# Hybrid layer: stick-breaking attention beside a state-space branch, gated and projected

A Trainium2 kernel in Tile, and a series of changes to it. Each change is traced through the code, then its result is given.

The kernel processes 1,024 prompt tokens and 32 decode tokens through input projections, a state-space branch, an eight-head attention branch, gating, normalisation and an output projection. For attention, `s1_unit` and `decode_s1` form scores on the tensor engine, take two sigmoids of each score into `c` and `be`, and `s1_fin` runs a reversed running product over `c` and multiplies it into `be`. `s3_unit` and `decode_s3` transpose those weights into `wt` tiles and queue the products with the values in `pvq`, a first-in first-out list that holds back `LAG` entries. `pipeline` interleaves the first stage of one unit with the second stage of an earlier one, and `weave` fills gaps with projections. Pools with fixed slot counts and tracked tile dependencies order the engines and the DMA queues.

## The inputs

The reference program's inputs, by name, type and shape:

~~~text
x_prompt: float32 [1, 1024, 1024]
x_sample: float32 [1, 32, 1024]
cache_k: float32 [1, 1, 1024, 8, 64]
cache_v: float32 [1, 1, 1024, 8, 64]
state_ssm_re: float32 [1, 1, 32, 64]
state_ssm_im: float32 [1, 1, 32, 64]
ln_g: float32 [1, 1024]
w_in: float32 [1, 1024, 3072]
ssm_a_re: float32 [1, 32, 64]
ssm_a_im: float32 [1, 32, 64]
ssm_log_dt: float32 [1, 32]
ssm_b_re: float32 [1, 32, 64, 16]
ssm_b_im: float32 [1, 32, 64, 16]
ssm_c_re: float32 [1, 32, 16, 64]
ssm_c_im: float32 [1, 32, 16, 64]
ssm_d: float32 [1, 512]
w_glu: float32 [1, 512, 512]
b_glu: float32 [1, 512]
g_att: float32 [1, 512]
g_ssm: float32 [1, 512]
w_out: float32 [1, 1024, 1024]
final_g: float32 [1024]
~~~

## The kernel

This version passes the check below. Parts that the changes do not touch are left out, as marked.

~~~python
import math
from contextlib import ExitStack
import concourse.bass as bass
import concourse.tile as tile
from concourse import mybir
from concourse._compat import with_exitstack
F32 = mybir.dt.float32
F32R = mybir.dt.float32r
BF = mybir.dt.bfloat16
I32 = mybir.dt.int32
AF = mybir.ActivationFunctionType
OP = mybir.AluOpType
D = 1024
TP = 1024
TS = 32
T = TP + TS
H = 8
KT = D // 128
EPS = 1e-6
TC = [(0, 256), (256, 384), (640, 416)]
NM = 416
NCH = 133
NB = 134
NK = 25
RSS = 52
RSW = 60
LEAD = 1
WARM = 9
SQP = ()
SQD = 0
WL = {1: ((1, slice(0, 1)),), 2: ((0, slice(1, 3)), (1, slice(1, 3))), 4: ((0, slice(3, 8)),), 5: ((1, slice(3, 8)),)}
PREP = [("w", 1, slice(0, 1)), ("x", 1), ("w", 0, slice(1, 3)), ("w", 1, slice(1, 3)), ("x", 2), ("p", 3), ("s", 0), ("x", 3), ("w", 0, slice(3, 5)), ("p", 3), ("x", 4), ("w", 1, slice(3, 5)), ("s", 1), ("p", 4), ("x", 5), ("w", 0, slice(5, 8)), ("s", 2), ("p", 5), ("x", 6), ("w", 1, slice(5, 8)), ("x", 7), ("l", 4), ("l", 5), ("p", 60), ("s", 3), ("s", 4), ("s", 5), ("s", 6), ("s", 7)]
PST = 45
TMB = 2
WDVE = 8
OY = 2000.0
OZ = 3000.0
PUT = 1
WAIT = {'md': (0, 0, 6, 0), 'Tm': (11, 14, 6, 0), 'ud': (1, 1, 0, 4), 'ul': (8, 3, 1, 1), 'yd': (1, 0, 3, 2), 'yj': (5, 0, 1, 3), 'W': (1, 7, 1, 4), 'U': (8, 8, 3, 12), 'b': (2, 1, 1, 1), 'S': (1, 5, 1, 1), 'V': (4, 1, 4, 1), 'glu': (14, 11, 10), 'T': (1, 4, 3, 1), 'y': (17, 10, 16, 20), 'gate': (9, 9, 7, 8)}
MAGIC = 12582912.0
TURN = 6.2831845
NEG = -1e30
CW = 1057
RATIO = (2.15, 1.2, 1.35, 0.9, 1.8, 0.7, 1.55, 0.95)
LAG = 2
NWT = 4
MORE = {274: 2000, 268: -500, 119: -1000, 144: -500, 150: 1000, 206: -1500, 322: 500, 329: -1000, 17: 2000, 15: -500, 151: 1500, 131: 500, 125: -1500, 209: 1000, 118: -1000, 114: 1000, 112: 500, 190: -1500, 194: 500}
GPW = (128, 256, 384, 512, 640, 896, 1024)
ST = 2
DY = 1800.0
WY = 500.0
WSTEP = {(1, 1): 0, (2, 1): 256, (2, 5): 512}
DEC = [(2, 1, 3), (3, 0, 1)]
EARLY = (0,)
ORDER = [f"{n}{m}" for n in "us" for m in range(4)] + [f"g{p}" for p in EARLY] + ["q0", "k0", "v0"]
# ... lines 56 to 61 left out
def hymba_step(ctx, tc, xT, xn, w_in, ln_g, kcT, vc, w_glu, b_glu, w_out, g_att, g_ssm, final_g,
# ... lines 63 to 65 left out
    const = ctx.enter_context(tc.tile_pool(name="const", bufs=1))
    big = ctx.enter_context(tc.tile_pool(name="big", bufs=1))
    wst = ctx.enter_context(tc.tile_pool(name="wst", bufs=2))
    dram = ctx.enter_context(tc.tile_pool(name="dram", bufs=1, space=bass.MemoryType.DRAM))
    psum = ctx.enter_context(tc.tile_pool(name="psum", bufs=1, space=bass.MemoryType.PSUM))
    ctx.enter_context(tc.manual_schedule())
    def pt(tag, n):
        return psum.tile([128, 512], F32, name=tag, tag=tag, bufs=n)
    def p_pj():
        return pt("pj", 2)
    def p_z():
        return pt("z", 2)
    def p_tr():
        return pt("tr", 2)
    def p_pv():
        return pt("pv", 2)
    def act(out, in_, f=AF.Copy, **kw):
        nc.scalar.activation(out, in_, f, **kw)
    def tt(out, a, b, op, eng=None):
        (eng or nc.vector).tensor_tensor(out, a, b, op)
    def ts(out, a, s1, s2, o1, o2=None, eng=None):
        if o2 is None:
            (eng or nc.vector).tensor_scalar(out, a, s1, None, o1)
        else:
            (eng or nc.vector).tensor_scalar(out, a, s1, s2, o1, o2)
    lng = const.tile([128, KT], F32, name="lng")
    xh = big.tile([128, KT, T], F32R, name="xh")
    xl = big.tile([128, KT, T], F32R, name="xl")
    raw_t, hi_t, lo_t = {}, {}, {}
    NWC = 24
    def w_load(ci):
        r = wst.tile([128, KT // 2, 128], F32, name="w_raw")
        nc.scalar.dma_start(r, w_in[ci // 2][:, KT // 2 * (ci % 2):KT // 2 * (ci % 2 + 1)])
        raw_t[ci] = r
    def w_split(ci, eng=None):
        if ci % 2 == 0:
            hi_t[ci // 2] = wst.tile([128, KT, 128], F32R, name="w_hi")
            lo_t[ci // 2] = wst.tile([128, KT, 128], F32R, name="w_lo")
# ... lines 104 to 108 left out
    V, QK, GA = [[ORDER.index(f"{a}{p}") for p in range(4)] for a in ("v", "q", "g")]
    ident = const.tile([128, 128], F32, name="ident")
    identb = const.tile([128, 128], BF, name="identb")
    maskb = const.tile([128, 160], BF, name="maskb")
    ones = const.tile([128, 1], F32, name="ones")
    nc.vector.memset(ones, 1.0)
    mhalf = const.tile([128, 1], F32, name="mhalf")
    nc.vector.memset(mhalf, -0.5)
    gatt = const.tile([128, 4], F32, name="gatt")
    gssm = const.tile([128, 4], F32, name="gssm")
    bglu = const.tile([128, 4], F32, name="bglu")
    rsA = const.tile([128, 9], F32, name="rsA")
    rsS = const.tile([128, 9], F32, name="rsS")
    Q = {}
    def open_pair0():
        p0 = ctx.enter_context(tc.tile_pool(name="p0", bufs=1))
        Q["A"] = p0.tile([128, TP], F32R, name="qA")
        Q["K"] = p0.tile([128, TP], F32R, name="kA")
        qB[0] = p0.tile([128, TP], F32R, name="qB0")
        kB[0] = p0.tile([128, TP], F32R, name="kB0")
        Q["KL"] = p0.tile([128, TP], F32R, name="kLA")
        kL[0] = p0.tile([128, TP], F32R, name="kL0")
        nc.gpsimd.memset(Q["KL"][64:128].bitcast(F32), 0.0)
        nc.gpsimd.memset(kL[0][0:64].bitcast(F32), 0.0)
        vS[0] = p0.tile([128, 8, 128], F32, name="vS0")
        Q["BD"] = p0.tile([128, 4, 64], F32, name="BD")
        nc.gpsimd.memset(Q["BD"], 0.0)
        Q["KS"] = p0.tile([128, 4, TS], F32, name="KS")
        Q["p"] = p0
    qB, kB, kL, vS = {}, {}, {}, {}
    kvst = ctx.enter_context(tc.tile_pool(name="kvst", bufs=2))
    ssm_d = dram.tile([128, 4, T], F32, name="ssm_d")
    att_d = dram.tile([128, 4, T], F32, name="att_d")
    gs_d = dram.tile([128, 4, T], F32, name="gs_d")
    tga_d = dram.tile([128, 4, T], F32, name="tga_d")
    yp_d = dram.tile([T, D], F32, name="yp_d")
    vs_d = dram.tile([TS, 4, 128], F32, name="vs_d")
    def rsqrt(out, src, inv_n, t1, t2):
        g = nc.gpsimd
        ts(t1, src, inv_n, EPS, OP.mult, OP.add, g)
        tt(out, t1, mhalf[:t1.shape[0]].to_broadcast(list(t1.shape)), OP.pow, g)
        tt(t2, out, out, OP.mult, g)
        tt(t2, t2, t1, OP.mult, g)
        ts(t2, t2, -0.5, 1.5, OP.mult, OP.add, g)
        tt(out, out, t2, OP.mult, g)
    def sums(rs, sq):
# ... lines 155 to 157 left out
        for b in range(9):
            n = min(128, T - 128 * b)
            nc.tensor.matmul(pp[:n, b:b + 1], sq[:, 128 * b:128 * b + n], ones,
                             start=True, stop=True)
        nc.vector.tensor_copy(s_[:, 0:8], pp[:, 0:8])
# ... lines 163 to 165 left out
    ss = s2.enter_context(tc.tile_pool(name="ss", bufs=1))
    pin = ss.tile([128, 3, 16], F32, name="pin")
    mds = [dram.tile([256, 128], F32, name=f"md{i}") for i in range(2)]
    zz = ss.tile([128, 128], F32, name="zz", tag="WT")
    nc.vector.memset(zz, 0.0)
    xTr = xT.rearrange("(k p) t -> p k t", p=128)
    rsx = const.tile([128, T], F32, name="rsx")
    xin = tc.tile_pool(name="xin", bufs=1, side="right")
    xp = xin.__enter__()
    def x_split(k, c=slice(0, T)):
        act(xh[:, k, c], xr[k][:, c], scale=lng[:, k:k + 1])
        nc.vector.scalar_tensor_tensor(xl[:, k, c], xr[k][:, c], lng[:, k:k + 1], xh[:, k, c], OP.mult, OP.subtract)
# ... lines 178 to 185 left out
    rsc = const.tile([128, 9], F32, name="rsc")
    rst = const.tile([128, 2, 9], F32, name="rst")
# ... lines 188 to 206 left out
    def blk(b):
        return min(128, T - 128 * b), slice(128 * b, min(T, 128 * b + 128))
    w01 = [ss.tile([128, KT, 128], F32, name="w01", tag="U", bufs=2) for _ in range(2)]
    def w01_load(c, k, eng=None):
        (eng or nc.sync).dma_start(w01[c][:, k], w_in[c][:, k])
    def w01_split(c, k):
        act(hi_t[c][:, k], w01[c][:, k])
        tt(lo_t[c][:, k], w01[c][:, k], hi_t[c][:, k], OP.subtract)
    P = ss.tile([128, 24, 16], F32, name="P")
    PW = ss.tile([128, 2, 16, 9], F32, name="PW")
    n_p = [0]
    def pv():
        n_p[0] += 1
        return P[:, n_p[0] - 1]
    def stt(out, a, sc, b_, o1, o2):
        nc.vector.scalar_tensor_tensor(out, a, sc, b_, o1, o2)
    def exp_(out, x, t1, t2):
# ... lines 224 to 240 left out
        ki = ss.tile([128, 16], I32, name="ki")
# ... lines 242 to 285 left out
    def some(n):
        for _ in range(n):
            next(pa, None)
    xr = [xp.tile([128, T], F32, name=f"xr{k}") for k in range(KT)]
    for c in range(2):
        hi_t[c] = wst.tile([128, KT, 128], F32R, name="w_hi")
        lo_t[c] = wst.tile([128, KT, 128], F32R, name="w_lo")
# ... lines 293 to 308 left out
    cst = ss.tile([128, 160], F32, name="cst", tag="V", bufs=2)
# ... lines 310 to 334 left out
    def spawn(g):
        tasks.append([0, g])
# ... lines 337 to 348 left out
    def p_c():
        n_b[0] += 1
        return p_pv() if n_b[0] % 3 == 2 else p_pj()
    def after(f, m):
        if m >= 0:
            yield f"{f}{m}"
    n_b = [0]
    later = []
    def run_later():
        for f in list(later):
            f[0] -= 1
            if f[0] <= 0:
                later.remove(f)
                f[1]()
# ... lines 363 to 380 left out
    def proj_first(evacs, banks):
# ... lines 382 to 404 left out
        for c in range(2):
            hi_t.pop(c), lo_t.pop(c)
    def put(dst, src):
        later.append([PUT, lambda: nc.sync.dma_start(dst, src)])
    def scaled(i, t0, n, ps, st):
        o = st.tile([128, NM], F32, name="kv_out")
        tt(o[:, :n], ps[:, :n], rsx[:, t0:t0 + n], OP.mult)
        return o
    def flush():
        while later:
            run_later()
    def split_q(p, st):
        def evac(i, t0, n, ps):
            m = min(n, TP - t0)
            c = slice(t0, t0 + m)
            qo = scaled(i, t0, n, ps, st)
            qa, qb = Q["A"], qB[p % 2]
            act(qa[0:64, c], qo[0:64, :m])
            act(qb[64:128, c], qo[64:128, :m])
            tt(qa[64:128, c], qo[0:64, :m], qa[0:64, c], OP.subtract)
            tt(qb[0:64, c], qo[64:128, :m], qb[64:128, c], OP.subtract)
            if m < n:
                for hh in range(2):
                    r = slice(64 * hh, 64 * hh + 64)
                    act(Q["BD"][r, p, 32 * hh:32 * hh + 32], qo[r, m:n])
        return evac
    def split_k(p, st):
        def evac(i, t0, n, ps):
            m = min(n, TP - t0)
            c = slice(t0, t0 + m)
            ko = scaled(i, t0, n, ps, st)
            put(kT_out[p * 128:(p + 1) * 128, t0:t0 + n], ko[:, :n])
            ka, kb, kl = Q["K"], kB[p % 2], kL[p % 2]
            act(ka[0:64, c], ko[0:64, :m])
            act(kb[64:128, c], ko[64:128, :m])
            tt(Q["KL"][0:64, c], ko[0:64, :m], ka[0:64, c], OP.subtract)
            tt(kl[64:128, c], ko[64:128, :m], kb[64:128, c], OP.subtract)
            act(ka[64:128, c], ko[0:64, :m])
            act(kb[0:64, c], ko[64:128, :m])
            if m < n:
                act(Q["KS"][:, p], ko[:, m:n])
        return evac
    def split_v(p, st):
        def evac(i, t0, n, ps):
            vo = scaled(i, t0, n, ps, st)
            put(vT_out[p * 128:(p + 1) * 128, t0:t0 + n], vo[:, :n])
            def fin():
                m = min(n, TP - t0)
                nb = m // 128
                pp = p_tr()
                for b in range(nb):
                    nc.tensor.transpose(pp[:, b * 128:(b + 1) * 128], vo[:, b * 128:(b + 1) * 128], ident)
                if m < n:
                    nc.tensor.transpose(pp[0:TS, nb * 128:(nb + 1) * 128], vo[:, m:n], ident)
                b0 = t0 // 128
                act(vS[p % 2][:, b0:b0 + nb], pp[:, :nb * 128].rearrange("p (b c) -> p b c", b=nb))
                if m < n:
                    e = pp[0:TS, nb * 128:(nb + 1) * 128]
                    vn = st.tile([128, NM], F32, name="kv_out")
                    act(vn[0:TS, 0:128], e)
                    put(vs_d[:, p], vn[0:TS, 0:128])
            later.append([5, fin])
        return evac
    def silu(i, t0, n, ps, st, dst):
        zo = scaled(i, t0, n, ps, st)
        sg = st.tile([128, NM], F32, name="kv_out")
        act(sg[:, :n], zo[:, :n], AF.Sigmoid)
        tt(sg[:, :n], sg[:, :n], zo[:, :n], OP.mult)
        put(dst[:, t0:t0 + n], sg[:, :n])
    def ga_evac(p, st):
        def evac(i, t0, n, ps):
            silu(i, t0, n, ps, st, tga_d[:, p])
        return evac
    def drain(g):
        for _ in g:
            pass
    with ExitStack() as s1:
        Y1 = {}
        def open_y1():
# ... lines 484 to 486 left out
            y1 = s1.enter_context(tc.tile_pool(name="y1", bufs=1, side="right"))
            Y1["y"] = y1.tile([128, 4, T], F32, name="y_nat")
            Y1["p"] = y1
            done.add("open")
        h0t = ss.tile([128, 2, 16], F32, name="h0t")
        nc.sync.dma_start(h0t, h0)
        bm = ss.tile([128, 2, 16, 16], F32, name="bm", tag="Y")
        nc.sync.dma_start(bm, bmat)
        dst = ss.tile([128, 32], F32, name="dst")
        nc.sync.dma_start(dst, dsk)
        kidx = ss.tile([128, NK], F32, name="kidx")
        nc.sync.dma_start(kidx, consts_in[:, 288:288 + NK])
        gp = nc.gpsimd
        hpi = ss.tile([128, 1], F32, name="hpi")
        nc.vector.memset(hpi, math.pi / 2)
        def sincos(s_out, c_out, u, t1):
            act(s_out, u, AF.Sin, scale=TURN)
            stt(t1, u, -1.0, u, OP.mult, OP.min)
            act(c_out, t1, AF.Sin, scale=TURN, bias=hpi)
        def cms(ore, oim, ar, ai, br, bi, t, eng=None, conj=False):
            for o, a, b, c, d, f in ((ore, ar, br, ai, bi, conj), (oim, ar, bi, ai, br, not conj)):
                tt(o, a, b, OP.mult, eng)
# ... lines 509 to 513 left out
        def cm(*a):
            for _ in cms(*a):
                pass
        def cmw(out, a, s, b, t):
# ... lines 518 to 523 left out
            yield
        def cmr(out, a, b, t, conj=False):
            r = [a[:, i:i + 1].to_broadcast(list(b.shape)) for i in range(2)]
            tt(t, r[1], b[:, ::-1], OP.mult)
# ... lines 528 to 533 left out
        bb = ss.tile([128, 2, 16, 16], F32, name="bb")
        fin = ss.tile([128, 4, 16], F32, name="fin")
# ... lines 536 to 543 left out
        def params_c():
            t9 = ss.tile([128, 16, 8], F32, name="t9", tag="Ms")
# ... lines 546 to 550 left out
        def params_d():
# ... lines 552 to 562 left out
            tb = ss.tile([128, 16, 16], F32, name="tb", tag="tW")
# ... lines 564 to 568 left out
        M = {m: {} for m in range(4)}
        RT = ss.tile([128, 2, 16, NK], F32, name="RT")
        def angles():
            u = ss.tile([128, 16, NK], F32, name="ang_u", tag="E")
            v = ss.tile([128, 16, NK], F32, name="ang_v", tag="W")
# ... lines 574 to 596 left out
        def s_tables(m):
# ... lines 598 to 601 left out
            cb = ss.tile([128, 2, 4, 32], F32, name="cb")
            nc.sync.dma_start(cb, cbd[:, :, g])
            cv = ss.tile([128, 3, 4, 16], F32, name="cv")
# ... lines 605 to 609 left out
            Pm = ss.tile([128, 5, 4, 9], F32, name="Pm")
# ... lines 611 to 615 left out
            def two(t, i, c=None):
                a = t[:, i:i + 2].rearrange("p r q k -> p (r q) k")
                return (a if c is None else a[:, :, c][:, :, ::-1])[..., None].to_broadcast(sh)
            def three(t):
                return t.rearrange("p r q c -> p (r q) c")[:, :, None, :].to_broadcast([128, 12, 8, 16])
            yield "pd"
            Bm = ss.tile([128, 3, 4, 16], F32, name="Bm")
            act(Bm[:, 0:2], bb[:, :, g])
            act(Bm[:, 2], bb[:, 0, g])
            W = ss.tile([128, 2, 4, 8, 16], F32, name="W")
            t = ss.tile([128, 8, 8, 16], F32, name="tW")
# ... lines 627 to 631 left out
            FT = ss.tile([128, 3, 4, 8], F32, name="FT")
            act(FT[:, 0:2], RT[:, 0:1, g, 16:24].to_broadcast([128, 2, 4, 8]))
            act(FT[:, 2], RT[:, 1, g, 16:24], scale=-1.0)
            NR = ss.tile([128, 2, 4, 16], F32, name="NR")
# ... lines 636 to 639 left out
            rot = z["rot"] = ss.tile([128, 2, 4, NB], F32, name="rot", bufs=2)
# ... lines 641 to 652 left out
            dec = z["dec"] = ss.tile([128, 4, NB], F32, name="dec", bufs=2)
# ... lines 654 to 658 left out
            V = z["V"] = ss.tile([128, 2, 4, 8, 16], F32, name="V", bufs=2)
# ... lines 660 to 663 left out
        def s_mats(m):
# ... lines 665 to 669 left out
            WT = ss.tile([128, 2, 4, 128], F32, name="WT")
# ... lines 671 to 684 left out
            Ms = ss.tile([128, 16, 8], F32, name="Ms")
            act(Ms, pm[:, :128].rearrange("p (g c) -> p c g", c=16))
            yield 1
            dd = ss.tile([128, 16, 8], F32, name="dd")
# ... lines 689 to 700 left out
            Tm = Y1["p"].tile([128, 8, 128], F32, name="Tm", bufs=TMB)
# ... lines 702 to 707 left out
        def u_store(m, uj):
            if WAIT["ud"][m]:
                yield WAIT["ud"][m]
            UD[m] = dram.tile([8, 128, NCH], F32, name="ud", bufs=4)
            nc.sync.dma_start(UD[m].rearrange("j p n -> p j n"), uj)
            done.add(f"u{m}")
        def u_raw(m):
            uj = ss.tile([128, 8, NCH], F32, name="uj", bufs=2)
            def scale(i, t0, n):
                yield f"rs{i}"
                for o, r, c in parts(t0, n):
                    tt(uj[:, :, o], uj[:, :, o], jn(rsx[:, c]), OP.mult)
                if i == 2:
                    yield from u_store(m, uj)
            def evac(i, t0, n, ps):
                if i == 0:
                    nc.gpsimd.memset(uj[:, :, 128:129], 0.0)
                for o, r, c in parts(t0, n):
                    act(uj[:, :, o], jn(ps[:, r]))
                spawn(scale(i, t0, n))
            return evac
        def parts(t0, n):
            mm = min(n, TP - t0)
            return [(slice(c, c + (e - a) // 8), slice(a, e), slice(t0 + a, t0 + e))
                    for a, e, c in ((0, mm, t0 // 8), (mm, n, 129)) if e > a]
        def jn(a):
            return a.rearrange("p (n j) -> p j n", j=8)
        def u_evac(m):
            uj = None
            def evac(i, t0, n, ps):
                nonlocal uj
                if i == 0:
                    uj = ss.tile([128, 8, NCH], F32, name="uj", bufs=2)
                    nc.gpsimd.memset(uj[:, :, 128:129], 0.0)
                for o, r, c in parts(t0, n):
                    tt(uj[:, :, o], jn(ps[:, r]), jn(rsx[:, c]), OP.mult)
                if i == 2:
                    spawn(u_store(m, uj))
            return evac
        UD = {}
        def u_load(m):
# ... lines 749 to 751 left out
            U = ss.tile([128, 8, NCH], F32, name="U", bufs=2)
# ... lines 753 to 755 left out
        def s_states(m):
# ... lines 757 to 764 left out
            b = Y1["p"].tile([128, 2, 4, NB], F32, name="bst", bufs=2)
# ... lines 766 to 776 left out
            E = ss.tile([128, 2, 4, NB], F32, name="E")
            t = ss.tile([128, 2, 4, NB], F32, name="st_t")
# ... lines 779 to 798 left out
        def s_out(m):
# ... lines 800 to 806 left out
            Y = ss.tile([128, 8, NCH], F32, name="Y")
# ... lines 808 to 825 left out
            yd = dram.tile([128, 8, NCH], F32, name="yd", bufs=2)
# ... lines 827 to 831 left out
            yj = ss.tile([128, 8, NCH], F32, name="yj", tag="uj", bufs=2)
# ... lines 833 to 838 left out
        def gs_evac(m):
            def evac(i, t0, n, ps):
                put(gs_d[:, m, t0:t0 + n], scaled(i, t0, n, ps, kvst)[:, :n])
            return evac
        ev = {}
        def at_step(slot, k, f, *a):
            ev.setdefault((slot, k), []).append((f, a))
# ... lines 846 to 864 left out
        def open_glu():
# ... lines 866 to 869 left out
            gl = s1.enter_context(tc.tile_pool(name="gl", bufs=1, side="right"))
            G["p"] = gl
            Y1["sq"] = gl.tile([128, T], F32, name="sqS")
            G["h"] = gl.tile([128, 4, 512], F32R, name="wgh")
            G["l"] = gl.tile([128, 4, 512], F32R, name="wgl")
            ra = gl.tile([128, 3, 512], F32, name="wgra", tag="yh")
            rb = gl.tile([128, 1, 512], F32, name="wgrb", tag="yl")
# ... lines 877 to 887 left out
            def g(i, *a):
                yield f"rs{i}"
                yield f"u{m - 2}"
                f(i, *a)
            return lambda *a: spawn(g(*a))
        G = {}
        YH = {}
        def glu_y(i):
            t0, n = TC[i]
            gl = G["p"]
            yh = gl.tile([128, 4, NM], F32R, name="yh")
            yl = gl.tile([128, 4, NM], F32R, name="yl")
# ... lines 900 to 902 left out
        def glu(i):
# ... lines 904 to 908 left out
            for m in range(4):
# ... lines 910 to 914 left out
                sg = G["p"].tile([128, NM], F32, name="sg", bufs=2)
# ... lines 916 to 927 left out
        def gate_load(m):
            tg[m] = G["p"].tile([128, T], F32, name="gs", tag=("yl", "yh")[m % 2])
            nc.sync.dma_start(tg[m], gs_d[:, m])
        def ssm_gate():
# ... lines 932 to 935 left out
            for m in range(4):
                yv = Y1["y"][:, m]
                nc.vector.scalar_tensor_tensor(yv, yv, gssm[:, m:m + 1], tg[m], OP.mult, OP.mult)
                sg = Y1["p"].tile([128, T], F32, name="sgs", tag="bst", bufs=2)
# ... lines 940 to 950 left out
        def until(f):
            while f not in done:
                assert tasks
                tick()
        b0 = iter((p_z, p_z, p_pv, p_pj, p_pj, p_pv))
        slot(0, proj_first([u_raw(0), u_raw(1)], [lambda: next(b0)()] * 2))
        b2 = iter((p_z, p_z, p_pv))
        slot(2, proj(U0 + 2, lag(2), lambda: next(b2)()))
        slot(3, proj(U0 + 3, lag(3), p_c))
        for m in range(4):
            slot(4 + m, proj(GS0 + m, gs_evac(m), p_c))
        for n, p in enumerate(EARLY):
            slot(8 + n, proj(GA[p], ga_evac(p, kvst), p_c))
        until("G")
        n = 8 + len(EARLY)
        slot(n, proj(QK[0], split_q(0, kvst)))
        slot(n + 1, proj(QK[0] + 1, split_k(0, kvst)))
        slot(n + 2, proj(V[0], split_v(0, kvst)))
        while tasks:
            tick()
        flush()
    p1 = ctx.enter_context(tc.tile_pool(name="p1", bufs=1))
    Q["sqA"] = p1.tile([128, T], F32, name="sqA")
    s3 = ctx.enter_context(ExitStack())
    at = s3.enter_context(tc.tile_pool(name="at", bufs=1))
    qB[1] = at.tile([128, TP], F32R, name="qB1")
    kB[1] = at.tile([128, TP], F32R, name="kB1")
    kL[1] = at.tile([128, TP], F32R, name="kL1")
    nc.gpsimd.memset(kL[1][0:64].bitcast(F32), 0.0)
    vS[1] = at.tile([128, 8, 128], F32, name="vS1")
    NC_ = 2
    cbuf = [at.tile([128, CW], F32, name=f"cb{i}") for i in range(NC_)]
    for c in cbuf:
        nc.vector.memset(c[:, CW - 1:CW], 1.0)
# ... lines 985 to 988 left out
    attS = at.tile([128, 4, TS], F32, name="attS")
    SC = 1.0 / 8.0
    def z_tile(mms, width, dst, mask):
        ps = p_z()
        for i, (a, b, nn) in enumerate(mms):
            nc.tensor.matmul(ps[:, :nn], a, b, start=(i == 0), stop=(i == len(mms) - 1 and mask is None))
        if mask is not None:
            nc.tensor.matmul(ps[:, width - mask.shape[1]:width], identb, mask, start=False, stop=True)
        act(dst[0], ps[:, :width], AF.Sigmoid, scale=-SC)
        act(dst[1], ps[:, :width], AF.Sigmoid, scale=SC)
    def beta(n):
        if n <= 512:
            return at.tile([128, 512], F32, name="betaS", bufs=2)
        return at.tile([128, CW - 1], F32, name="betaL", bufs=4)
    def c_tile():
        n_c[0] += 1
        return cbuf[n_c[0] % NC_]
    def s1_unit(p, h, j, out):
        q = Q["A"] if h == 0 else qB[p % 2]
# ... lines 1008 to 1011 left out
        for t in (2 * j, 2 * j + 1):
            n = 128 * (t + 1)
            c, be = c_tile(), beta(n if t % 2 else n + 128)
            out.append(be)
            o = CW - 1 - n
            qs = slice(128 * t, 128 * t + 128)
            for s0 in range(0, nm, 512):
                e = min(s0 + 512, max(n, s0 + 256))
                w = min(e, n) - s0
                mms = [(q[:, qs], k[:, s0:e], e - s0), (q[:, qs], kl[:, s0:e], e - s0)]
                z_tile(mms, w, (c[:, o + s0:o + s0 + w], be[:, s0:s0 + w]),
                       maskb[:, 0:128] if s0 + w == n else None)
                if fin is not None:
                    s1_fin(*fin)
                    fin = None
                yield 2 * (e - s0 + 6) / 2.4 + 55
            fin = c, be, n
        s1_fin(*fin)
    def s1_fin(c, be, n):
        o = CW - 1 - n
        cc = c[:, o:CW - 1]
        nc.vector.tensor_tensor_scan(cc[:, ::-1], cc[:, ::-1], cc[:, ::-1], 1.0, OP.mult, OP.bypass)
        tt(be[:, :n], be[:, :n], c[:, o + 1:CW], OP.mult, nc.gpsimd if n in GPW else None)
    st_q = []
    def run_st(n=1):
        for f in st_q:
            f[0] -= n
        while st_q and st_q[0][0] <= 0:
            st_q.pop(0)[1]()
    pvq = []
    n_g = [0, 0]
    n_w = [0]
    def pop_pv():
        _, c, f = pvq.pop(0)
        f()
        return c
    def push_pv(ids, cost, f):
        pvq.append((min(ids), cost, f))
        c = 0.0
        while len(pvq) > LAG:
            c += pop_pv()
        return c
    def w_tile():
        n_w[0] += 1
        while any(i <= n_w[0] - NWT for i, _, _ in pvq):
            pop_pv()
        return at.tile([128, 512], F32, name="wt", bufs=NWT)
    def wt_copy(pp, c0, n, nk=128):
        w = w_tile()
        if c0:
            nc.gpsimd.memset(w[:, 0:c0], 0.0)
        act(w[:nk, c0:n], pp[:nk, c0:n])
        return w
    def s3_unit(p, h, j, ba, bb_):
# ... lines 1066 to 1068 left out
        if h == 1:
            n_g[0] += 1
            while n_g[1] < n_g[0] - 2:
                pop_pv()
            tg = at.tile([128, 256], F32, name="tg", bufs=2)
            nc.sync.dma_start(tg, tga_d[:, p, 256 * j:256 * j + 256])
# ... lines 1075 to 1086 left out
        def end():
            if h == 0:
                attT[p, j] = at.tile([128, 256], F32, name="attT", bufs=4)
            a = attT[p, j]
            main = slice(64 * h, 64 * h + 64)
            oth = slice(64 - 64 * h, 128 - 64 * h)
            ps = st["ps"]
            act(a[main], ps[oth, 0:256])
            tt(a[main], ps[main, 0:256], a[main], OP.add)
            if h == 1:
                c = slice(256 * j, 256 * j + 256)
                add_sq(p, c, a)
                nc.vector.scalar_tensor_tensor(a, a, gatt[:, p:p + 1], tg, OP.mult, OP.mult)
                st_q.append([ST, lambda: nc.sync.dma_start(att_d[:, p, c], a)])
                n_g[1] += 1
                if j == 1:
                    flags.add(f"att{p}")
        for kp in range(j + 1):
            last = kp == j
            k0, k1 = 2 * kp, 2 * kp + 1
            if last:
                lay = [(bb_, k1, 128), (ba, k0, 256), (bb_, k0, 384)]
                blocks = [(k1, 0), (k0, 256)]
# ... lines 1110 to 1114 left out
            for b, kb, c0 in lay:
                nc.tensor.transpose(pp[:, c0:c0 + 128], b[:, 128 * kb:128 * kb + 128], ident)
            w = wt_copy(pp, 128 if last else 0, 512)
            yield 121 * len(lay)
            yield push_pv([n_w[0]], 4 * 262 / 2.4, pv_mm(blocks, w))
    def chain(*gs):
        for g in gs:
            r = yield from g
        return r
    kraw = {}
    def k_load(qd, i):
        p = 2 * qd + i % 2
        kraw[i] = at.tile([128, 512], F32, name="kc_raw", bufs=4)
        nc.sync.dma_start(kraw[i], kcT[p * 128:(p + 1) * 128, 512 * (i // 2):512 * (i // 2) + 512])
    def v_load(qd, i):
        kraw[i] = at.tile([128, 2, 256], F32, name="kc_raw", bufs=4)
        if i == 4:
            nc.sync.dma_start(kraw[i][0:TS, 0], vs_d[:, 2 * qd:2 * qd + 2].rearrange("k p c -> k (p c)"))
            return
        nc.sync.dma_start(kraw[i], vc[256 * i:256 * i + 256, 256 * qd:256 * qd + 256]
                          .rearrange("(b k) c -> k b c", k=128))
    def decode_s1(qd, out):
        c, be = c_tile(), beta(CW - 1)
        out.append(be)
        for i in range(4):
            p = 2 * qd + i % 2
            if i % 2 == 0:
                ps = p_z()
            nc.tensor.matmul(ps[64 * (i % 2):64 * (i % 2) + 64], Q["BD"][:, p], kraw.pop(i), start=True, stop=True)
            if i < 2:
                k_load(qd, i + 2)
            else:
                v_load(qd, i - 2)
            if i % 2:
                sg = slice(512 * (i // 2), 512 * (i // 2) + 512)
                act(c[:, sg], ps, AF.Sigmoid, scale=-SC)
                act(be[:, sg], ps, AF.Sigmoid, scale=SC)
            yield DY
        ps = p_z()
        for i in range(2):
            r = slice(64 * i, 64 * i + 64)
            nc.tensor.matmul(ps[r, :TS], Q["BD"][:, 2 * qd + i], Q["KS"][:, 2 * qd + i], start=True, stop=False)
            nc.tensor.matmul(ps[r, :TS], identb[:, r], maskb[:, 128:160], start=False, stop=True)
        act(c[:, 1024:1056], ps[:, :TS], AF.Sigmoid, scale=-SC)
        act(be[:, 1024:1056], ps[:, :TS], AF.Sigmoid, scale=SC)
        yield 600.0
        s1_fin(c, be, CW - 1)
    def decode_s3(qd, be):
        st = {"n": 0}
        def mm(blocks, w, v, nk, last=False):
            def f():
                if st["n"] == 0:
                    st["ps"] = p_pv()
                for i, b in enumerate(blocks):
                    for r in (0, 64):
                        nc.tensor.matmul(st["ps"][r:r + 64, 0:128], w[0:nk, 128 * b + r:128 * b + r + 64],
                                         v[0:nk, i, 2 * r:2 * r + 128], start=(st["n"] == 0), stop=last)
                    st["n"] += 1
                if last:
                    R = kvst.tile([128, NM], F32, name="kv_out")
                    for i in range(4):
                        r = slice(32 * i, 32 * i + 32)
                        act(R[r, 0:64], st["ps"][r, 64 * (i % 2):64 * (i % 2) + 64])
                    st["R"] = R
            return f
        def end():
            pp = p_tr()
            nc.tensor.transpose(pp[0:64, 0:128], st["R"][:, 0:64], ident)
            pr = pp[0:64, 0:128].rearrange("p (a h q) -> p h a q", h=2, q=32)
            for h in range(2):
                act(attS[64 * h:64 * h + 64, 2 * qd:2 * qd + 2], pr[:, h])
            for p in (2 * qd, 2 * qd + 1):
                a = attS[:, p]
                add_sq(p, slice(TP, T), a)
                nc.vector.scalar_tensor_tensor(a, a, gatt[:, p:p + 1], tgs[:, p % 2], OP.mult, OP.mult)
                nc.sync.dma_start(att_d[:, p, TP:T], a)
            flags.add(f"dec{qd}")
        tgs = at.tile([128, 2, TS], F32, name="tgs")
        for g in range(3):
            if g == 2:
                nc.sync.dma_start(tgs, tga_d[:, 2 * qd:2 * qd + 2, TP:T])
            nb = 4 if g < 2 else 1
            nk = 128 if g < 2 else TS
            pp = p_tr()
            for b in range(nb):
                k0 = 512 * g + 128 * b
                nc.tensor.transpose(pp[0:nk, b * 128:b * 128 + 128], be[:, k0:k0 + nk], ident)
            w = wt_copy(pp, 0, 128 * nb, nk=nk)
            idw = n_w[0]
            yield 121.0 * nb
            if g == 2:
                yield push_pv([idw], 500.0, mm([0], w, kraw.pop(4), TS, True))
                break
            for i in (2 * g, 2 * g + 1):
                yield DY / 2
                yield push_pv([idw], 1000.0, mm([2 * (i % 2), 2 * (i % 2) + 1], w, kraw.pop(i), 128))
                if i < 3:
                    v_load(qd, i + 2)
        yield push_pv([1 << 30], 150.0, end)
    def pipeline():
        units = []
        for p in range(4):
            for h in range(2):
                for j in (3, 0, 2, 1):
                    units.append((p, h, j))
                    if (p, h, j) in DEC:
                        units.append(("dec", DEC.index((p, h, j))))
        live = []
        def tail(u, out):
            if u[0] == "dec":
                yield from decode_s3(u[1], out[0])
            else:
                yield from s3_unit(*u, *out)
        for i, u in enumerate(units + [None, None]):
            out = []
            if u is None:
                first = iter(())
                n1 = 0
            elif u[0] == "dec":
                first = decode_s1(u[1], out)
                n1 = 6
            else:
                p, h, j = u
                if (h, j) == (0, 3):
                    yield f"qkv{p}"
                ratio[0] = RATIO[2 * p + h]
                first = s1_unit(p, h, j, out)
                n1 = 2 * (1 + j // 2)
            second, n3 = iter(()), 0
            if len(live) == 2 or u is None:
                v = live.pop(0)
                second = tail(*v)
                n3 = 13 if v[0][0] == "dec" else 2 * v[0][2] + 2
            if units[i + 1:i + 2] and units[i + 1] and units[i + 1][0] == "dec":
                k_load(units[i + 1][1], 0)
                k_load(units[i + 1][1], 1)
            a = b = 0
            e1 = e3 = False
            yield 0.0
            while not (e1 and e3):
                if not e1 and (e3 or a * n3 <= b * n1):
                    a += 1
                    x = next(first, None)
                    e1 = x is None
                else:
                    b += 1
                    x = next(second, None)
                    e3 = x is None
                if x is not None:
                    yield x
            if u is not None:
                live.append((u, out))
                if u[0] != "dec" and u[1:] == (0, 1):
                    flags.add(f"A{u[0]}")
                if u[0] != "dec" and u[1:] == (1, 1):
                    flags.add(f"S1_{u[0]}")
        while pvq:
            yield pop_pv()
    def add_sq(p, c, a):
        s = Q["sqA"]
        if p == 0:
            act(s[:, c], a, AF.Square)
        else:
            t = kvst.tile([128, NM], F32, name="kv_out")
            n = c.stop - c.start
            act(t[:, :n], a, AF.Square)
            tt(s[:, c], s[:, c], t[:, :n], OP.add, nc.gpsimd)
    def flag(f):
        flags.add(f)
        yield 0.0
    def need(f):
        flush()
        yield f
    def weave(main, fill):
        wait = [None, False]
        def step():
            if wait[0] is not None:
                if wait[0] not in flags:
                    return None
                wait[0] = None
            try:
                c = next(fill)
            except StopIteration:
                wait[1] = True
                return None
            if isinstance(c, str):
                wait[0] = c
                return 0.0
            return c
        have = 0.0
        for i, c in enumerate(main):
            if isinstance(c, str):
                while c not in flags:
                    assert step() is not None, c
                have = 0.0
                continue
            have = min(have + c * ratio[0] + MORE.get(i, 0.0), 4000.0)
            while have > 0 and not wait[1]:
                d = step()
                if d is None:
                    break
                have -= d
    wr = {}
    def wout_load(k):
        if k % 4 in (1, 2):
            wr[k] = wst.tile([128, D], F32, name="wraw2", tag=("w_hi", "w_lo")[k % 4 - 1])
            nc.sync.dma_start(wr[k], w_out[:, k])
            return
        for c in range(2):
            wr[k, c] = wst.tile([128, 512], F32, name="w_raw")
            nc.sync.dma_start(wr[k, c], w_out[:, k, 512 * c:512 * c + 512])
    def wout_split(k):
        full = wr.pop(k, None)
        for c in range(2):
            cs = slice(512 * c, 512 * c + 512)
            r = full[:, cs] if full is not None else wr.pop((k, c))
            act(xh[:, k, cs], r)
            tt(xl[:, k, cs], r, xh[:, k, cs], OP.subtract, nc.gpsimd if c else None)
            yield WY
    HALF = (slice(0, 512), slice(512, 1024))
    LAST = (slice(0, 512), slice(512, 768), slice(768, 1024))
    B = {}
    def open_out():
        p0 = Q["p"]
        B["O"] = p0.tile([128, 2, 4, 128], F32, name="O", tag="kL0")
        B["x"] = [p0.tile([128, D], F32, name=f"x{i}", tag=t) for i, t in enumerate(("qB0", "kB0"))]
    def open_x():
        x = Q["p"].tile([128, 2, D], F32, name="x23", tag="vS0")
        B["x"] += [x[:, 0], x[:, 1]]
    def o_load(d, b, B=B, i=None):
        n, tsl = blk(b)
        i = b if i is None else i
        nc.sync.dma_start(B["O"][:, i % 2, :, :n], d[:, :, tsl])
    def x_load_(d, b, B=B, i=None):
        n, tsl = blk(b)
        i = b if i is None else i
        nc.sync.dma_start(B["x"][i % 4][:n], d[tsl])
# ... lines 1352 to 1358 left out
    def out_half(br, rs, b, bank, B=B, i=None):
# ... lines 1360 to 1362 left out
        for cs in HALF if n == 128 else LAST:
# ... lines 1364 to 1379 left out
            if br and n < 128:
                t = wst.tile([128, 512], F32, name="w_raw")
                act(t[:n, :m], ps[n:2 * n, :m])
                nc.vector.scalar_tensor_tensor(o, t[:n, :m], r, o, OP.mult, OP.add)
    def piece(t, c0):
        n = t.shape[2]
        cs = slice(c0, c0 + n)
        for k, e in ((0, None), (2, nc.gpsimd)):
            act(xh[:, 4 + k:6 + k, cs], t[:, k:k + 2])
            tt(xl[:, 4 + k:6 + k, cs], t[:, k:k + 2], xh[:, 4 + k:6 + k, cs], OP.subtract, e)
    def piece_load(c0, n, tag):
        t = wst.tile([128, 4, n], F32, name="wraw4", tag=tag)
        nc.sync.dma_start(t, w_out[:, 4:8, c0:c0 + n])
        wr[c0] = t, c0
    def wout_pre():
        for c0, n, tag in ((0, 256, "w_hi"), (256, 256, "w_lo"), (512, 128, "w_raw"), (640, 128, "w_raw")):
            piece_load(c0, n, tag)
        yield 0.0
    def wout_step(i, k):
        if i:
            out_early()
        if (i, k) in WSTEP:
            piece(*wr.pop(WSTEP[i, k]))
    def out_early():
        if "S1_2" in flags and "O" not in B:
            open_out()
            for i in range(2):
                o_load(ssm_d, order[i], B, i)
                x_load_(xn, order[i], B, i)
    def wout_ssm():
# ... lines 1410 to 1412 left out
        B["S"] = [wst.tile([128, 2, 4, 128], F32R, name=f"S{i}", tag=t) for i, t in ((0, "w_hi"), (1, "w_lo"))]
# ... lines 1414 to 1442 left out
    def ssm_store(i):
        n, tsl = blk(order[i])
        nc.sync.dma_start(yp_d[tsl], B["x"][i % 4][:n])
    def gate(p, **kw):
        return [] if p in EARLY else [proj(GA[p], ga_evac(p, kvst), **kw)]
    def qk(p, **kw):
        return [need(f"A{p - 1}"), proj(QK[p], split_q(p, kvst)), proj(QK[p] + 1, split_k(p, kvst), **kw),
                flag(f"qkv{p}")]
# ... lines 1451 to 1464 left out
    with ExitStack() as s4:
        ou = s4.enter_context(tc.tile_pool(name="ou", bufs=1))
        gf = ou.tile([128, D], F32, name="gf")
        C = {"O": Q["p"].tile([128, 2, 4, 128], F32, name="O", tag="qA"),
             "S": [Q["p"].tile([128, 2, 4, 128], F32R, name="S0", tag="kA"),
                   ou.tile([128, 2, 4, 128], F32R, name="S1")],
             "x": [ou.tile([128, D], F32, name=f"x{i}") for i in range(4)]}
        def loads(i):
            o_load(att_d, order[i], C, i)
            x_load_(yp_d, order[i], C, i)
# ... lines 1475 to 1481 left out
        R = {}
        def norm(i, c):
            n, _ = blk(order[i])
            pieces = HALF if n == 128 else LAST
            if c == 0:
                R[i] = ou.tile([128, 4], F32, name="s2_", bufs=2)
# ... lines 1488 to 1490 left out
            sq = ou.tile([128, 512], F32, name="sqy", bufs=2)
# ... lines 1492 to 1499 left out
            if c == len(pieces) - 1:
# ... lines 1501 to 1504 left out
                tt(y, y, t, OP.mult, g)
        def scale(i, cs=slice(0, D)):
            n, _ = blk(order[i])
            y = C["x"][i % 4][:n, cs]
            nc.vector.scalar_tensor_tensor(y, y, R[i][:n, 1:2], gf[:n, cs], OP.mult, OP.mult)
        def store(i, cs=slice(0, D)):
            n, tsl = blk(order[i])
            nc.sync.dma_start(y_out[tsl, cs], C["x"][i % 4][:n, cs])
        n_o = [0]
        def bank():
            n_o[0] += 1
            return p_z() if n_o[0] % 2 else p_pj()
# ... lines 1517 to 1563 left out
def _layout(i):
    import numpy as np
    f = np.float32
    A = {k: np.asarray(v) for k, v in i.items()}
# ... lines 1568 to 1606 left out
_OUTS = [("y_out", (T, D)), ("kT_out", (512, T)), ("vT_out", (512, T)), ("st_out", (128, 4, 16))]
def kernel(**inputs):
# ... lines 1609 to 1613 left out
    for name, a in _layout(inputs).items():
        a = np.ascontiguousarray(a)
        arrays[f"in_{name}"] = a
        args.append(nc.dram_tensor(f"in_{name}", a.shape, mybir.dt.from_np(a.dtype), kind="ExternalInput").ap())
    for name, shape in _OUTS:
        args.append(nc.dram_tensor(name, shape, F32, kind="ExternalOutput").ap())
# ... lines 1620 to 1630 left out
~~~

## The check

Each version is built for the chip and then run in the instruction-level simulator with its race detector on. The run must end, and the outputs must be finite and agree with the reference within bounds. A version can fail by a data race (a PSUM bank conflict among them), a semaphore race, a deadlock, NaN or inf, wrong values, a read of memory that it has not written, or a refusal by the build. The simulator fills memory that was never written with NaN and refuses most reads of bytes that still belong to an earlier tile. Tile gives a tile its slot at its first write; tiles of one tag take their slots in the order in which the code first writes them, while other ready work may be reordered; a deadlock over slots is found when the kernel is built.

## Change 1, to the kernel above

~~~diff
--- before.py
+++ after.py
@@ -131,7 +131,7 @@
         nc.gpsimd.memset(Q["KL"][64:128].bitcast(F32), 0.0)
         nc.gpsimd.memset(kL[0][0:64].bitcast(F32), 0.0)
         vS[0] = p0.tile([128, 8, 128], F32, name="vS0")
-        Q["BD"] = p0.tile([128, 4, 64], F32, name="BD")
+        Q["BD"] = p0.tile([128, 4, 128], F32, name="BD")
         nc.gpsimd.memset(Q["BD"], 0.0)
         Q["KS"] = p0.tile([128, 4, TS], F32, name="KS")
         Q["p"] = p0
@@ -1124,10 +1124,10 @@
     kraw = {}
     def k_load(qd, i):
         p = 2 * qd + i % 2
-        kraw[i] = at.tile([128, 512], F32, name="kc_raw", bufs=4)
+        kraw[i] = at.tile([128, 512], F32, name="kc_raw", bufs=2)
         nc.sync.dma_start(kraw[i], kcT[p * 128:(p + 1) * 128, 512 * (i // 2):512 * (i // 2) + 512])
     def v_load(qd, i):
-        kraw[i] = at.tile([128, 2, 256], F32, name="kc_raw", bufs=4)
+        kraw[i] = at.tile([128, 2, 256], F32, name="kc_raw", bufs=2)
         if i == 4:
             nc.sync.dma_start(kraw[i][0:TS, 0], vs_d[:, 2 * qd:2 * qd + 2].rearrange("k p c -> k (p c)"))
             return
@@ -1140,7 +1140,7 @@
             p = 2 * qd + i % 2
             if i % 2 == 0:
                 ps = p_z()
-            nc.tensor.matmul(ps[64 * (i % 2):64 * (i % 2) + 64], Q["BD"][:, p], kraw.pop(i), start=True, stop=True)
+            nc.tensor.matmul(ps, Q["BD"][:, p], kraw.pop(i), start=(i % 2 == 0), stop=(i % 2 == 1))
             if i < 2:
                 k_load(qd, i + 2)
             else:
@@ -1150,13 +1150,10 @@
                 act(c[:, sg], ps, AF.Sigmoid, scale=-SC)
                 act(be[:, sg], ps, AF.Sigmoid, scale=SC)
             yield DY
-        ps = p_z()
-        for i in range(2):
-            r = slice(64 * i, 64 * i + 64)
-            nc.tensor.matmul(ps[r, :TS], Q["BD"][:, 2 * qd + i], Q["KS"][:, 2 * qd + i], start=True, stop=False)
-            nc.tensor.matmul(ps[r, :TS], identb[:, r], maskb[:, 128:160], start=False, stop=True)
-        act(c[:, 1024:1056], ps[:, :TS], AF.Sigmoid, scale=-SC)
-        act(be[:, 1024:1056], ps[:, :TS], AF.Sigmoid, scale=SC)
+        mms = []
+        for p in (2 * qd, 2 * qd + 1):
+            mms.append((Q["BD"][:, p], Q["KS"][:, p], 32))
+        z_tile(mms, 32, (c[:, 1024:1056], be[:, 1024:1056]), maskb[:, 128:160])
         yield 600.0
         s1_fin(c, be, CW - 1)
     def decode_s3(qd, be):
@@ -1166,15 +1163,14 @@
                 if st["n"] == 0:
                     st["ps"] = p_pv()
                 for i, b in enumerate(blocks):
-                    for r in (0, 64):
-                        nc.tensor.matmul(st["ps"][r:r + 64, 0:128], w[0:nk, 128 * b + r:128 * b + r + 64],
-                                         v[0:nk, i, 2 * r:2 * r + 128], start=(st["n"] == 0), stop=last)
+                    nc.tensor.matmul(st["ps"][:, 0:256], w[0:nk, 128 * b:128 * b + 128], v[0:nk, i],
+                                     start=(st["n"] == 0), stop=last)
                     st["n"] += 1
                 if last:
                     R = kvst.tile([128, NM], F32, name="kv_out")
                     for i in range(4):
                         r = slice(32 * i, 32 * i + 32)
-                        act(R[r, 0:64], st["ps"][r, 64 * (i % 2):64 * (i % 2) + 64])
+                        act(R[r, 0:64], st["ps"][r, 64 * i:64 * i + 64])
                     st["R"] = R
             return f
         def end():
~~~

The change widens `Q["BD"]` to 128 columns, merges the decode matmuls of two pairs into full-height accumulations, and gives `kc_raw` two slots. Two things are to be checked: whether `split_q` puts the two pairs of a group in disjoint columns of `Q["BD"]`, and whether each `v_load` waiting for a `kc_raw` slot is freed by a queued `mm` that does not wait behind it.

`split_q` stores each pair with `act(Q["BD"][r, p, 32 * hh:32 * hh + 32], qo[r, m:n])`. For `hh` 0 and 1 that is columns 0 to 63, whatever `p` is; columns 64 to 127 keep the zeros of the memset. A column of the stationary operand becomes a row of `ps`. In `decode_s1` the matmul of `i` = 0 has `start` true and that of `i` = 1 has it false, so it adds to what was written, as the Trainium skill's page "PSUM — Partial Sum Buffer" states. Rows 0 to 63 hold the sum of two pairs' scores and rows 64 to 127 hold zero: the pairs are not disjoint.

With two slots, `v_load(qd, i + 2)` takes the slot of entry `i`, whose `mm` was pushed one line earlier. That `mm` reads `w` and entry `i`, neither of which comes through the later load, and `pvq` is popped from the front. The slots are freed.

`R` takes the odd pair's heads from rows with zero scores and the even pair's from mixed scores, so the decode output is wrong.

Verdict: it gives wrong values.

Result: the version gave wrong values.

~~~text
output 0 (1, 1024, 1024): relative error 1.209e-06 (under 2e-2 is asked for); farthest at (0, 151, 379): -77.52670288085938 for -77.52690887451172
output 1 (1, 32, 1024): relative error 3.309e-01 (under 2e-2 is asked for); farthest at (0, 0, 822): 55.815879821777344 for -4.652795791625977
output 2 (1, 1, 1024, 8, 64): relative error 5.952e-07 (under 2e-2 is asked for); farthest at (0, 0, 853, 5, 6): -2.262543201446533 for -2.26254940032959
output 3 (1, 1, 1024, 8, 64): relative error 5.957e-07 (under 2e-2 is asked for); farthest at (0, 0, 560, 6, 3): 3.1960811614990234 for 3.19608736038208
output 4 (1, 1, 32, 64): relative error 6.933e-07 (under 2e-2 is asked for); farthest at (0, 0, 9, 28): 0.026218969374895096 for 0.026219002902507782
[cut]
~~~

## Change 2, to the kernel above

~~~diff
--- before.py
+++ after.py
@@ -988,12 +988,10 @@
     ratio = [1.0]
     attS = at.tile([128, 4, TS], F32, name="attS")
     SC = 1.0 / 8.0
-    def z_tile(mms, width, dst, mask):
+    def z_tile(mms, width, dst):
         ps = p_z()
         for i, (a, b, nn) in enumerate(mms):
-            nc.tensor.matmul(ps[:, :nn], a, b, start=(i == 0), stop=(i == len(mms) - 1 and mask is None))
-        if mask is not None:
-            nc.tensor.matmul(ps[:, width - mask.shape[1]:width], identb, mask, start=False, stop=True)
+            nc.tensor.matmul(ps[:, :nn], a, b, start=(i == 0), stop=(i == len(mms) - 1))
         act(dst[0], ps[:, :width], AF.Sigmoid, scale=-SC)
         act(dst[1], ps[:, :width], AF.Sigmoid, scale=SC)
     def beta(n):
@@ -1019,8 +1017,7 @@
                 e = min(s0 + 512, max(n, s0 + 256))
                 w = min(e, n) - s0
                 mms = [(q[:, qs], k[:, s0:e], e - s0), (q[:, qs], kl[:, s0:e], e - s0)]
-                z_tile(mms, w, (c[:, o + s0:o + s0 + w], be[:, s0:s0 + w]),
-                       maskb[:, 0:128] if s0 + w == n else None)
+                z_tile(mms, w, (c[:, o + s0:o + s0 + w], be[:, s0:s0 + w]))
                 if fin is not None:
                     s1_fin(*fin)
                     fin = None
~~~

The change drops the `mask` argument from `z_tile` and, with it, the matmul of `identb` and `maskb` that closed each diagonal tile in `s1_unit`. Two things are to be checked: whether entries of `be` above the diagonal are zero when `s3_unit` transposes them, and whether entries of `c` above the diagonal are one when `s1_fin` scans them.

In `s1_unit` the tile of queries `t` covers `n = 128 * (t + 1)` keys, so its last 128 columns hold keys that come after some of its queries. `z_tile` now sums only the two matmuls with `k` and `kl` and applies both sigmoids. For query row 0 of `t` = 0, keys 1 to 127 lie above the diagonal and get the sigmoid of an ordinary finite score, which is greater than zero. `s3_unit` transposes these blocks of `be` whole (`(bb_, k1, 128)` and `(ba, k0, 256)`), so later keys enter the weights.

The same scores give `c` a value below one. `s1_fin` scans `cc[:, ::-1]`, from the last key down, and multiplies `be[:, :n]` by `c[:, o + 1:CW]`. For that query, `be` of key 0 is multiplied by 127 factors from keys it must not see, where each should be one.

Both errors reach the prompt's attention. `decode_s1` adds `maskb[:, 128:160]` by its own matmuls, so the decode tokens keep theirs.

Verdict: it gives wrong values.

Result: the version gave wrong values.

~~~text
output 0 (1, 1024, 1024): relative error 9.604e-01 (under 2e-2 is asked for); farthest at (0, 5, 589): -76.22478485107422 for 29.09031867980957
output 1 (1, 32, 1024): relative error 9.850e-07 (under 2e-2 is asked for); farthest at (0, 22, 399): 19.410890579223633 for 19.41103744506836
output 2 (1, 1, 1024, 8, 64): relative error 5.952e-07 (under 2e-2 is asked for); farthest at (0, 0, 853, 5, 6): -2.262543201446533 for -2.26254940032959
output 3 (1, 1, 1024, 8, 64): relative error 5.957e-07 (under 2e-2 is asked for); farthest at (0, 0, 560, 6, 3): 3.1960811614990234 for 3.19608736038208
output 4 (1, 1, 32, 64): relative error 6.933e-07 (under 2e-2 is asked for); farthest at (0, 0, 9, 28): 0.026218969374895096 for 0.026219002902507782
[cut]
~~~

## Change 3, to the kernel above

~~~diff
--- before.py
+++ after.py
@@ -980,8 +980,9 @@
     vS[1] = at.tile([128, 8, 128], F32, name="vS1")
     NC_ = 2
     cbuf = [at.tile([128, CW], F32, name=f"cb{i}") for i in range(NC_)]
-    for c in cbuf:
-        nc.vector.memset(c[:, CW - 1:CW], 1.0)
+    own = at.tile([128, TP], F32, name="own")
+    nc.gpsimd.memset(own[:, 0:TP - 128], 0.0)
+    nc.gpsimd.tensor_copy(own[:, TP - 128:TP], ident)
     n_c = [0]
     attT = {}
     flags = set()
~~~

The change replaces the memset of the last column of each `cbuf` tile with a new F32 tile `own`, filled with zeros and a copy of `ident`. Two things are to be checked: whether the pool `at` has room for `own` beside its other tiles, and whether column `CW - 1` of each `cbuf` is written before `s1_fin` reads `c[:, o + 1:CW]`.

`own` is 1,024 F32 columns, 4,096 bytes per partition. The printed tiles of `at` sum to 69,128 bytes, hence 73,224 with it. `xh` and `xl` take 67,584, `wst` 20,480, `p0` 34,304, `p1` 4,224, `kvst` 3,328 and the printed `const` tiles under 6,000. The sum lies below the roughly 208 KiB per partition that the Trainium skill's page "SBUF — State Buffer" gives, so room is not what decides.

`CW` is 1057, so the column is 1056. `z_tile` writes `c[:, o + s0:o + s0 + w]`, which ends at `o + n` = 1056, exclusive; `decode_s1` ends with `c[:, 1024:1056]`; the scan writes `c[:, o:CW - 1]`. None passes column 1055, and the memset that covered 1056 is gone.

The first unit is `(0, 0, 3)`. Its `t` = 6 has `n` = 896, and `c_tile` counts up before indexing, so it returns `cbuf[1]`. `s1_fin` then reads `c[:, 161:1057]`. Pool `at` opens after the `s1` pools, `gl` among them, have closed, so its tiles can reuse their bytes; column 1056 was never made the new tile's by a write, and this read is refused.

Verdict: it reads memory that it has not written, or goes out of bounds.

Result: the version read memory that it had not written, or went out of bounds.

~~~text
RuntimeError: Attempt to read data for sbuf tensor cb1_2482 (id: 263) accessed memory that's potentially conflicting with
  - wgl_1722 (line 874, id: 194)
~~~

## Change 4, to the kernel above

~~~diff
--- before.py
+++ after.py
@@ -131,7 +131,7 @@
         nc.gpsimd.memset(Q["KL"][64:128].bitcast(F32), 0.0)
         nc.gpsimd.memset(kL[0][0:64].bitcast(F32), 0.0)
         vS[0] = p0.tile([128, 8, 128], F32, name="vS0")
-        Q["BD"] = p0.tile([128, 4, 64], F32, name="BD")
+        Q["BD"] = p0.tile([128, 4, 128], F32, name="BD")
         nc.gpsimd.memset(Q["BD"], 0.0)
         Q["KS"] = p0.tile([128, 4, TS], F32, name="KS")
         Q["p"] = p0
@@ -426,7 +426,8 @@
             if m < n:
                 for hh in range(2):
                     r = slice(64 * hh, 64 * hh + 64)
-                    act(Q["BD"][r, p, 32 * hh:32 * hh + 32], qo[r, m:n])
+                    s = 32 * (2 * (p % 2) + hh)
+                    act(Q["BD"][r, p, s:s + 32], qo[r, m:n])
         return evac
     def split_k(p, st):
         def evac(i, t0, n, ps):
@@ -1124,10 +1125,10 @@
     kraw = {}
     def k_load(qd, i):
         p = 2 * qd + i % 2
-        kraw[i] = at.tile([128, 512], F32, name="kc_raw", bufs=4)
+        kraw[i] = at.tile([128, 512], F32, name="kc_raw", bufs=2)
         nc.sync.dma_start(kraw[i], kcT[p * 128:(p + 1) * 128, 512 * (i // 2):512 * (i // 2) + 512])
     def v_load(qd, i):
-        kraw[i] = at.tile([128, 2, 256], F32, name="kc_raw", bufs=4)
+        kraw[i] = at.tile([128, 2, 256], F32, name="kc_raw", bufs=2)
         if i == 4:
             nc.sync.dma_start(kraw[i][0:TS, 0], vs_d[:, 2 * qd:2 * qd + 2].rearrange("k p c -> k (p c)"))
             return
@@ -1140,7 +1141,7 @@
             p = 2 * qd + i % 2
             if i % 2 == 0:
                 ps = p_z()
-            nc.tensor.matmul(ps[64 * (i % 2):64 * (i % 2) + 64], Q["BD"][:, p], kraw.pop(i), start=True, stop=True)
+            nc.tensor.matmul(ps, Q["BD"][:, p], kraw.pop(i), start=(i % 2 == 0), stop=(i % 2 == 1))
             if i < 2:
                 k_load(qd, i + 2)
             else:
@@ -1150,13 +1151,10 @@
                 act(c[:, sg], ps, AF.Sigmoid, scale=-SC)
                 act(be[:, sg], ps, AF.Sigmoid, scale=SC)
             yield DY
-        ps = p_z()
-        for i in range(2):
-            r = slice(64 * i, 64 * i + 64)
-            nc.tensor.matmul(ps[r, :TS], Q["BD"][:, 2 * qd + i], Q["KS"][:, 2 * qd + i], start=True, stop=False)
-            nc.tensor.matmul(ps[r, :TS], identb[:, r], maskb[:, 128:160], start=False, stop=True)
-        act(c[:, 1024:1056], ps[:, :TS], AF.Sigmoid, scale=-SC)
-        act(be[:, 1024:1056], ps[:, :TS], AF.Sigmoid, scale=SC)
+        mms = []
+        for p in (2 * qd, 2 * qd + 1):
+            mms.append((Q["BD"][:, p], Q["KS"][:, p], 32))
+        z_tile(mms, 32, (c[:, 1024:1056], be[:, 1024:1056]), maskb[:, 128:160])
         yield 600.0
         s1_fin(c, be, CW - 1)
     def decode_s3(qd, be):
@@ -1166,15 +1164,14 @@
                 if st["n"] == 0:
                     st["ps"] = p_pv()
                 for i, b in enumerate(blocks):
-                    for r in (0, 64):
-                        nc.tensor.matmul(st["ps"][r:r + 64, 0:128], w[0:nk, 128 * b + r:128 * b + r + 64],
-                                         v[0:nk, i, 2 * r:2 * r + 128], start=(st["n"] == 0), stop=last)
+                    nc.tensor.matmul(st["ps"][:, 0:256], w[0:nk, 128 * b:128 * b + 128], v[0:nk, i],
+                                     start=(st["n"] == 0), stop=last)
                     st["n"] += 1
                 if last:
                     R = kvst.tile([128, NM], F32, name="kv_out")
                     for i in range(4):
                         r = slice(32 * i, 32 * i + 32)
-                        act(R[r, 0:64], st["ps"][r, 64 * (i % 2):64 * (i % 2) + 64])
+                        act(R[r, 0:64], st["ps"][r, 64 * i:64 * i + 64])
                     st["R"] = R
             return f
         def end():
~~~

The change gives each pair its own columns in a wider `Q["BD"]`, merges the decode matmuls into full-height accumulations, and gives `kc_raw` two slots. Two things are to be checked: whether the rows of `ps` that `Q["BD"]` yields match the columns of `st["ps"]` copied into `R`, and whether each `v_load` waiting for a `kc_raw` slot is freed by a queued `mm` not waiting behind it.

`split_q` writes `Q["BD"][r, p, s:s + 32]` with `s = 32 * (2 * (p % 2) + hh)`: the even pair fills columns 0 to 63, the odd pair 64 to 127, in a zeroed tile. The second matmul therefore adds zeros to the first pair's rows, and each `ps` is its own bank, so by the Trainium skill's page "PSUM — Partial Sum Buffer" a start elsewhere clears none of its bits. Rows `32 * i` belong to head `i`. `z_tile` treats the 32 new keys alike and adds `maskb`. `v_load` lays the new values out as `(p c)`, head `i` at columns `64 * i`, an order that the removed slices `2 * r` and `64 * (i % 2)` used for the cached values too, and `R` copies rows `32 * i` from exactly those. `end` unpacks `(a h q)`, where `i` is `2a + h`. Rows and columns match.

The tiles `k0` to `k3`, then `v0` to `v4`, alternate over two slots. Loads up to `v1` follow matmuls already issued. `v2`, `v3` and `v4` need the `mm` of `v0`, `v1` and `v2`, each pushed just before the load. Each `mm` reads only `w` and its own earlier entry, and `pvq` pops from the front, so none waits behind the load it frees.

Verdict: it passes the check.

Result: the version passed the check.

## Change 5, to the kernel above

~~~diff
--- before.py
+++ after.py
@@ -43,7 +43,9 @@
 CW = 1057
 RATIO = (2.15, 1.2, 1.35, 0.9, 1.8, 0.7, 1.55, 0.95)
 LAG = 2
+GRP = 1
 NWT = 4
+HB = 0.0
 MORE = {274: 2000, 268: -500, 119: -1000, 144: -500, 150: 1000, 206: -1500, 322: 500, 329: -1000, 17: 2000, 15: -500, 151: 1500, 131: 500, 125: -1500, 209: 1000, 118: -1000, 114: 1000, 112: 500, 190: -1500, 194: 500}
 GPW = (128, 256, 384, 512, 640, 896, 1024)
 ST = 2
@@ -980,20 +982,19 @@
     vS[1] = at.tile([128, 8, 128], F32, name="vS1")
     NC_ = 2
     cbuf = [at.tile([128, CW], F32, name=f"cb{i}") for i in range(NC_)]
-    for c in cbuf:
-        nc.vector.memset(c[:, CW - 1:CW], 1.0)
+    own = at.tile([128, TP], BF, name="own")
+    nc.gpsimd.memset(own[:, 0:TP - 128], 0.0)
+    nc.vector.tensor_copy(own[:, TP - 128:TP], ident)
     n_c = [0]
     attT = {}
     flags = set()
     ratio = [1.0]
     attS = at.tile([128, 4, TS], F32, name="attS")
     SC = 1.0 / 8.0
-    def z_tile(mms, width, dst, mask):
+    def z_tile(mms, width, dst):
         ps = p_z()
         for i, (a, b, nn) in enumerate(mms):
-            nc.tensor.matmul(ps[:, :nn], a, b, start=(i == 0), stop=(i == len(mms) - 1 and mask is None))
-        if mask is not None:
-            nc.tensor.matmul(ps[:, width - mask.shape[1]:width], identb, mask, start=False, stop=True)
+            nc.tensor.matmul(ps[:, :nn], a, b, start=(i == 0), stop=(i == len(mms) - 1))
         act(dst[0], ps[:, :width], AF.Sigmoid, scale=-SC)
         act(dst[1], ps[:, :width], AF.Sigmoid, scale=SC)
     def beta(n):
@@ -1019,8 +1020,7 @@
                 e = min(s0 + 512, max(n, s0 + 256))
                 w = min(e, n) - s0
                 mms = [(q[:, qs], k[:, s0:e], e - s0), (q[:, qs], kl[:, s0:e], e - s0)]
-                z_tile(mms, w, (c[:, o + s0:o + s0 + w], be[:, s0:s0 + w]),
-                       maskb[:, 0:128] if s0 + w == n else None)
+                z_tile(mms, w, (c[:, o + s0:o + s0 + w], be[:, s0:s0 + w]))
                 if fin is not None:
                     s1_fin(*fin)
                     fin = None
@@ -1048,8 +1048,9 @@
     def push_pv(ids, cost, f):
         pvq.append((min(ids), cost, f))
         c = 0.0
-        while len(pvq) > LAG:
-            c += pop_pv()
+        if len(pvq) >= LAG + GRP:
+            while len(pvq) > LAG:
+                c += pop_pv()
         return c
     def w_tile():
         n_w[0] += 1
@@ -1136,19 +1137,16 @@
     def decode_s1(qd, out):
         c, be = c_tile(), beta(CW - 1)
         out.append(be)
-        for i in range(4):
-            p = 2 * qd + i % 2
-            if i % 2 == 0:
-                ps = p_z()
-            nc.tensor.matmul(ps[64 * (i % 2):64 * (i % 2) + 64], Q["BD"][:, p], kraw.pop(i), start=True, stop=True)
-            if i < 2:
-                k_load(qd, i + 2)
-            else:
-                v_load(qd, i - 2)
-            if i % 2:
-                sg = slice(512 * (i // 2), 512 * (i // 2) + 512)
-                act(c[:, sg], ps, AF.Sigmoid, scale=-SC)
-                act(be[:, sg], ps, AF.Sigmoid, scale=SC)
+        for g in range(2):
+            ps = p_z()
+            for i in range(2):
+                nc.tensor.matmul(ps[64 * i:64 * i + 64], Q["BD"][:, 2 * qd + i], kraw.pop(2 * g + i), start=True, stop=True)
+            for i in (2 * g, 2 * g + 1):
+                v_load(qd, i)
+            sg = slice(512 * g, 512 * g + 512)
+            act(c[:, sg], ps, AF.Sigmoid, scale=-SC)
+            act(be[:, sg], ps, AF.Sigmoid, scale=SC)
+            yield DY
             yield DY
         ps = p_z()
         for i in range(2):
@@ -1171,7 +1169,7 @@
                                          v[0:nk, i, 2 * r:2 * r + 128], start=(st["n"] == 0), stop=last)
                     st["n"] += 1
                 if last:
-                    R = kvst.tile([128, NM], F32, name="kv_out")
+                    R = at.tile([128, 64], F32, name="dec_o")
                     for i in range(4):
                         r = slice(32 * i, 32 * i + 32)
                         act(R[r, 0:64], st["ps"][r, 64 * (i % 2):64 * (i % 2) + 64])
@@ -1192,6 +1190,9 @@
         tgs = at.tile([128, 2, TS], F32, name="tgs")
         for g in range(3):
             if g == 2:
+                while not st["n"]:
+                    pop_pv()
+                v_load(qd, 4)
                 nc.sync.dma_start(tgs, tga_d[:, 2 * qd:2 * qd + 2, TP:T])
             nb = 4 if g < 2 else 1
             nk = 128 if g < 2 else TS
@@ -1208,8 +1209,6 @@
             for i in (2 * g, 2 * g + 1):
                 yield DY / 2
                 yield push_pv([idw], 1000.0, mm([2 * (i % 2), 2 * (i % 2) + 1], w, kraw.pop(i), 128))
-                if i < 3:
-                    v_load(qd, i + 2)
         yield push_pv([1 << 30], 150.0, end)
     def pipeline():
         units = []
@@ -1246,8 +1245,8 @@
                 second = tail(*v)
                 n3 = 13 if v[0][0] == "dec" else 2 * v[0][2] + 2
             if units[i + 1:i + 2] and units[i + 1] and units[i + 1][0] == "dec":
-                k_load(units[i + 1][1], 0)
-                k_load(units[i + 1][1], 1)
+                for n in range(4):
+                    k_load(units[i + 1][1], n)
             a = b = 0
             e1 = e3 = False
             yield 0.0
@@ -1275,7 +1274,7 @@
         if p == 0:
             act(s[:, c], a, AF.Square)
         else:
-            t = kvst.tile([128, NM], F32, name="kv_out")
+            t = at.tile([128, 256], F32, name="sqt", bufs=2)
             n = c.stop - c.start
             act(t[:, :n], a, AF.Square)
             tt(s[:, c], s[:, c], t[:, :n], OP.add, nc.gpsimd)
@@ -1309,6 +1308,8 @@
                 have = 0.0
                 continue
             have = min(have + c * ratio[0] + MORE.get(i, 0.0), 4000.0)
+            if have < HB:
+                continue
             while have > 0 and not wait[1]:
                 d = step()
                 if d is None:
~~~

The change drops the mask from `z_tile`, replaces the `cbuf` memset with a tile `own`, regroups the decode loads and matmuls, and moves two scratch tiles to `at`. Two things are to be checked: whether column `CW - 1` of each `cbuf` is written before `s1_fin` reads it, and whether scores above the diagonal in `s1_unit` still leave `be` zero and `c` one.

Column `CW - 1` is column 1056. Writes into a tile from `c_tile` are `c[:, o + s0:o + s0 + w]` in `z_tile`, ending at `o + n` = 1056 exclusive, `c[:, sg]` and `c[:, 1024:1056]` in `decode_s1`, and the scan over `c[:, o:CW - 1]`. None passes column 1055; the loop that set column 1056 has made way for `own`. The first unit is `(0, 0, 3)`, whose `t` = 6 has `n` = 896. `c_tile` counts up first, so it returns `cbuf[1]`, and `s1_fin` reads `c[:, 161:1057]`. Since `at` opens after the pools of `s1`, `gl` included, were given back, its tiles can reuse their bytes, and that column has not been claimed by any write of the new tile. The read is refused.

In `s1_unit`, `z_tile` now adds nothing on the diagonal block. Scores above the diagonal stay ordinary finite numbers, so their sigmoids leave `be` above zero and `c` below one, and `s1_fin` still multiplies them in. That second fault would spoil the prompt's attention, but the refused read is in the first `s1_fin`, before any weight is transposed.

Verdict: it reads memory that it has not written, or goes out of bounds.

Result: the version read memory that it had not written, or went out of bounds.

~~~text
RuntimeError: Attempt to read data for sbuf tensor cb1_2482 (id: 263) accessed memory that's potentially conflicting with
  - wgl_1722 (line 876, id: 194)
~~~
